# Shortening the tail before each RMS norm: last projection in output order, split token sums, halved output stores

A Trainium2 kernel in Tile, reviewed for correctness before it was run.

## The reference

~~~python
import math
import jax, jax.numpy as jnp
from jax import lax
import numpy as np
D_MODEL = 1024
BATCH = 1
SEQ = 128
DEPTH = 2
DEC_BATCH = 1
DEC_SEQ = 256
PAST_LEN = 128
GRID_W = 64
D_FF = 2816
S5_WIDTH = 512
S5_GROUP = 16
S5_GROUPS = S5_WIDTH // S5_GROUP
S5_STATE = 64
CONV_WIDTH = 256
CONV_K = 31
SG_WIDTH = 256
SG_CHUNK = 128
SG_HEADS = 4
SG_HEAD_DIM = SG_WIDTH // SG_HEADS
N_BRANCH = 3
IN_COLS = S5_WIDTH + 2 * CONV_WIDTH + 2 * SG_WIDTH
N_MOD = 9
EPS = 1e-6
kernel_name = 'hybrid_s5_conv_sgmlp_diffusion_step'
def _rmsnorm(x, g):
    xf = x.astype(jnp.float32)
    y = xf * lax.rsqrt(jnp.mean(xf * xf, axis=-1, keepdims=True) + EPS)
    return (y * g.astype(jnp.float32)).astype(x.dtype)
def _layernorm(x, g, b):
    xf = x.astype(jnp.float32)
    mu = jnp.mean(xf, axis=-1, keepdims=True)
    var = jnp.mean(jnp.square(xf - mu), axis=-1, keepdims=True)
    y = (xf - mu) * lax.rsqrt(var + EPS)
    return (y * g.astype(jnp.float32) + b.astype(jnp.float32)).astype(x.dtype)
def _swiglu(h, w1, w2):
    g, u = jnp.split(h @ w1, 2, axis=-1)
    return (jax.nn.silu(g) * u) @ w2
def _cmul(ar, ai, br, bi):
    return ar * br - ai * bi, ar * bi + ai * br
def _ssm_combine(e1, e2):
    a1r, a1i, b1r, b1i = e1
    a2r, a2i, b2r, b2i = e2
    ar, ai = _cmul(a2r, a2i, a1r, a1i)
    br, bi = _cmul(a2r, a2i, b1r, b1i)
    return ar, ai, br + b2r, bi + b2i
def _s5_direction(u, a_re, a_im, log_dt, b_re, b_im, c_re, c_im, h0, reverse):
    f32 = jnp.float32
    a_re = a_re.astype(f32); a_im = a_im.astype(f32)
    b_re = b_re.astype(f32); b_im = b_im.astype(f32)
    c_re = c_re.astype(f32); c_im = c_im.astype(f32)
    dt = jnp.exp(log_dt.astype(f32))[:, None]
    mag = jnp.exp(a_re * dt)
    abar_r, abar_i = mag * jnp.cos(a_im * dt), mag * jnp.sin(a_im * dt)
    den = a_re * a_re + a_im * a_im
    nr, ni = abar_r - 1.0, abar_i
    qr = (nr * a_re + ni * a_im) / den
    qi = (ni * a_re - nr * a_im) / den
    bbar_r = qr[..., None] * b_re - qi[..., None] * b_im
    bbar_i = qr[..., None] * b_im + qi[..., None] * b_re
    bu_r = jnp.einsum('gph,blgh->blgp', bbar_r, u)
    bu_i = jnp.einsum('gph,blgh->blgp', bbar_i, u)
    first = -1 if reverse else 0
    ir, ii = _cmul(abar_r, abar_i, h0[..., 0].astype(f32), h0[..., 1].astype(f32))
    bu_r = bu_r.at[:, first].add(ir)
    bu_i = bu_i.at[:, first].add(ii)
    ar = jnp.broadcast_to(abar_r, bu_r.shape)
    ai = jnp.broadcast_to(abar_i, bu_i.shape)
    _, _, sr, si = lax.associative_scan(_ssm_combine, (ar, ai, bu_r, bu_i), reverse=reverse, axis=1)
    y = jnp.einsum('ghp,blgp->blgh', c_re, sr) - jnp.einsum('ghp,blgp->blgh', c_im, si)
    last = 0 if reverse else -1
    h_final = jnp.stack([sr[:, last], si[:, last]], axis=-1)
    return y, h_final
def _s5_branch(z, P, l, h0):
    bn, L, _ = z.shape
    zf = z.astype(jnp.float32)
    u = zf.reshape(bn, L, S5_GROUPS, S5_GROUP)
    ys, hs = [], []
    for d, rev in ((0, False), (1, True)):
        y, hT = _s5_direction(u, P['s5_a_re'][l, d], P['s5_a_im'][l, d], P['s5_log_dt'][l, d],
                              P['s5_b_re'][l, d], P['s5_b_im'][l, d],
                              P['s5_c_re'][l, d], P['s5_c_im'][l, d], h0[:, d], rev)
        ys.append(y)
        hs.append(hT)
    y = (ys[0] + ys[1]).reshape(bn, L, S5_WIDTH) + P['s5_d'][l].astype(jnp.float32) * zf
    y = jax.nn.gelu(y)
    y = y * jax.nn.sigmoid(y @ P['s5_w_glu'][l].astype(jnp.float32))
    return y.astype(z.dtype), jnp.stack(hs, axis=1)
def _conv_branch(z, P, l):
    a, b = jnp.split(z, 2, axis=-1)
    g = a * jax.nn.sigmoid(b)
    w = P['conv_w'][l].astype(g.dtype)[:, None, :]
    y = lax.conv_general_dilated(g, w, window_strides=(1,), padding=[(CONV_K // 2, CONV_K // 2)],
                                 dimension_numbers=('NWC', 'WIO', 'NWC'),
                                 feature_group_count=CONV_WIDTH)
    y = y + P['conv_b'][l]
    y = _layernorm(y, P['conv_ln_g'][l], P['conv_ln_b'][l])
    return jax.nn.silu(y)
def _sgmlp_branch(z, P, l):
    bn, L, _ = z.shape
    z = jax.nn.gelu(z)
    u, v = jnp.split(z, 2, axis=-1)
    v = _layernorm(v, P['sg_ln_g'][l], P['sg_ln_b'][l])
    v = v.reshape(bn, L // SG_CHUNK, SG_CHUNK, SG_HEADS, SG_HEAD_DIM)
    s = jnp.einsum('hqk,bnkhc->bnqhc', P['sg_w'][l], v) + P['sg_b'][l].T[None, None, :, :, None]
    return u * s.reshape(bn, L, SG_WIDTH)
def _mixer(h, P, l, h0):
    z = h @ P['w_in'][l]
    z_a, z_b, z_c = jnp.split(z, [S5_WIDTH, S5_WIDTH + 2 * CONV_WIDTH], axis=-1)
    y_a, h_final = _s5_branch(z_a, P, l, h0)
    y_b = _conv_branch(z_b, P, l)
    y_c = _sgmlp_branch(z_c, P, l)
    gates = jax.nn.sigmoid(h @ P['w_gate'][l] + P['b_gate'][l])
    g_a, g_b, g_c = jnp.split(gates, N_BRANCH, axis=-1)
    merged = (g_a * (y_a @ P['w_br_a'][l]) + g_b * (y_b @ P['w_br_b'][l])
              + g_c * (y_c @ P['w_br_c'][l]))
    return merged @ P['w_out'][l], h_final
def _layer(x, cond, P, l, h0):
    mod = (jax.nn.silu(cond) @ P['w_mod'][l] + P['b_mod'][l]).reshape(cond.shape[0], N_MOD, 1, D_MODEL)
    sh1, sc1, gt1, sh2, sc2, gt2, sh3, sc3, gt3 = [mod[:, i] for i in range(N_MOD)]
    h = _rmsnorm(x, P['norm_g'][l, 0]) * (1.0 + sc1) + sh1
    x = x + 0.5 * gt1 * _swiglu(h, P['ffn_w1'][l, 0], P['ffn_w2'][l, 0])
    h = _rmsnorm(x, P['norm_g'][l, 1]) * (1.0 + sc2) + sh2
    y, h_final = _mixer(h, P, l, h0)
    x = x + gt2 * y
    h = _rmsnorm(x, P['norm_g'][l, 2]) * (1.0 + sc3) + sh3
    x = x + 0.5 * gt3 * _swiglu(h, P['ffn_w1'][l, 1], P['ffn_w2'][l, 1])
    return x, h_final
def _grid_pos_embed(n_tokens, dim):
    rows = n_tokens // GRID_W
    rr, cc = jnp.meshgrid(jnp.arange(rows, dtype=jnp.float32), jnp.arange(GRID_W, dtype=jnp.float32), indexing='ij')
    quarter = dim // 4
    omega = 1.0 / (10000.0 ** (jnp.arange(quarter, dtype=jnp.float32) / quarter))
    def emb(p):
        ang = p.reshape(-1)[:, None] * omega[None, :]
        return jnp.concatenate([jnp.sin(ang), jnp.cos(ang)], axis=-1)
    return jnp.concatenate([emb(rr), emb(cc)], axis=-1)
def setup_inputs(seed: int = 0) -> dict:
    key = jax.random.key(seed)
    ks = jax.random.split(key, 40)
    f32 = jnp.float32
    def nrm(k, shape, s):
        return jax.random.normal(k, shape, f32) * s
    n_idx = jnp.arange(S5_STATE, dtype=f32)
    s5a = (DEPTH, 2, S5_GROUPS, S5_STATE)
    s5b = (DEPTH, 2, S5_GROUPS, S5_STATE, S5_GROUP)
    s5c = (DEPTH, 2, S5_GROUPS, S5_GROUP, S5_STATE)
    return {
        'x_prompt': nrm(ks[0], (BATCH, SEQ, D_MODEL), 1.0),
        'x_sample': nrm(ks[1], (DEC_BATCH, DEC_SEQ, D_MODEL), 1.0),
        'state_ssm': nrm(ks[2], (DEC_BATCH, DEPTH, 2, S5_GROUPS, S5_STATE, 2), 0.1),
        'c': nrm(ks[3], (DEC_BATCH, D_MODEL), 1.0),
        'c_ctx': nrm(ks[4], (D_MODEL,), 1.0),
        'w_mod': nrm(ks[5], (DEPTH, D_MODEL, N_MOD * D_MODEL), 0.5 * D_MODEL ** -0.5),
        'b_mod': nrm(ks[6], (DEPTH, N_MOD * D_MODEL), 0.02),
        'norm_g': 1.0 + nrm(ks[7], (DEPTH, 3, D_MODEL), 0.02),
        'ffn_w1': nrm(ks[8], (DEPTH, 2, D_MODEL, 2 * D_FF), D_MODEL ** -0.5),
        'ffn_w2': nrm(ks[9], (DEPTH, 2, D_FF, D_MODEL), D_FF ** -0.5),
        'w_in': nrm(ks[10], (DEPTH, D_MODEL, IN_COLS), D_MODEL ** -0.5),
        'w_gate': nrm(ks[11], (DEPTH, D_MODEL, N_BRANCH * D_MODEL), D_MODEL ** -0.5),
        'b_gate': nrm(ks[12], (DEPTH, N_BRANCH * D_MODEL), 0.02),
        's5_a_re': -0.5 + nrm(ks[13], s5a, 0.01),
        's5_a_im': math.pi * n_idx + nrm(ks[14], s5a, 0.01),
        's5_log_dt': jax.random.uniform(ks[15], (DEPTH, 2, S5_GROUPS), f32, math.log(1e-3), math.log(1e-1)),
        's5_b_re': nrm(ks[16], s5b, (2 * S5_GROUP) ** -0.5),
        's5_b_im': nrm(ks[17], s5b, (2 * S5_GROUP) ** -0.5),
        's5_c_re': nrm(ks[18], s5c, S5_STATE ** -0.5),
        's5_c_im': nrm(ks[19], s5c, S5_STATE ** -0.5),
        's5_d': nrm(ks[20], (DEPTH, S5_WIDTH), 1.0),
        's5_w_glu': nrm(ks[21], (DEPTH, S5_WIDTH, S5_WIDTH), S5_WIDTH ** -0.5),
        'w_br_a': nrm(ks[22], (DEPTH, S5_WIDTH, D_MODEL), S5_WIDTH ** -0.5),
        'conv_w': nrm(ks[23], (DEPTH, CONV_K, CONV_WIDTH), CONV_K ** -0.5),
        'conv_b': nrm(ks[24], (DEPTH, CONV_WIDTH), 0.02),
        'conv_ln_g': 1.0 + nrm(ks[25], (DEPTH, CONV_WIDTH), 0.02),
        'conv_ln_b': nrm(ks[26], (DEPTH, CONV_WIDTH), 0.02),
        'w_br_b': nrm(ks[27], (DEPTH, CONV_WIDTH, D_MODEL), CONV_WIDTH ** -0.5),
        'sg_ln_g': 1.0 + nrm(ks[28], (DEPTH, SG_WIDTH), 0.02),
        'sg_ln_b': nrm(ks[29], (DEPTH, SG_WIDTH), 0.02),
        'sg_w': nrm(ks[30], (DEPTH, SG_HEADS, SG_CHUNK, SG_CHUNK), SG_CHUNK ** -0.5),
        'sg_b': 1.0 + nrm(ks[31], (DEPTH, SG_HEADS, SG_CHUNK), 0.02),
        'w_br_c': nrm(ks[32], (DEPTH, SG_WIDTH, D_MODEL), SG_WIDTH ** -0.5),
        'w_out': nrm(ks[33], (DEPTH, D_MODEL, D_MODEL), D_MODEL ** -0.5),
        'final_g': 1.0 + nrm(ks[34], (D_MODEL,), 0.02),
    }
def reference(x_prompt, x_sample, state_ssm, c, c_ctx, w_mod, b_mod, norm_g, ffn_w1, ffn_w2,
              w_in, w_gate, b_gate, s5_a_re, s5_a_im, s5_log_dt, s5_b_re, s5_b_im, s5_c_re, s5_c_im,
              s5_d, s5_w_glu, w_br_a, conv_w, conv_b, conv_ln_g, conv_ln_b, w_br_b,
              sg_ln_g, sg_ln_b, sg_w, sg_b, w_br_c, w_out, final_g):
    P = dict(w_mod=w_mod, b_mod=b_mod, norm_g=norm_g, ffn_w1=ffn_w1, ffn_w2=ffn_w2,
             w_in=w_in, w_gate=w_gate, b_gate=b_gate, s5_a_re=s5_a_re, s5_a_im=s5_a_im,
             s5_log_dt=s5_log_dt, s5_b_re=s5_b_re, s5_b_im=s5_b_im, s5_c_re=s5_c_re, s5_c_im=s5_c_im,
             s5_d=s5_d, s5_w_glu=s5_w_glu, w_br_a=w_br_a, conv_w=conv_w, conv_b=conv_b,
             conv_ln_g=conv_ln_g, conv_ln_b=conv_ln_b, w_br_b=w_br_b, sg_ln_g=sg_ln_g,
             sg_ln_b=sg_ln_b, sg_w=sg_w, sg_b=sg_b, w_br_c=w_br_c, w_out=w_out)
    xc = x_prompt
    h_zero = jnp.zeros((x_prompt.shape[0], 2, S5_GROUPS, S5_STATE, 2), jnp.float32)
    ctx_states = []
    for l in range(DEPTH):
        xc, h_final = _layer(xc, c_ctx[None, :], P, l, h_zero)
        ctx_states.append(h_final)
    y_prompt = _rmsnorm(xc, final_g)
    new_state_ssm = jnp.stack(ctx_states, axis=1)
    xs = x_sample + _grid_pos_embed(x_sample.shape[1], D_MODEL).astype(x_sample.dtype)[None]
    for l in range(DEPTH):
        xs, _ = _layer(xs, c, P, l, state_ssm[:, l])
    y_sample = _rmsnorm(xs, final_g)
    return (y_prompt, y_sample, new_state_ssm)
_first_inputs = setup_inputs
def setup_inputs(seed=0):
    import zlib
    import numpy as np
    out = dict(_first_inputs(seed))
    spreads = {}
    factors = {'state_ssm': 7.45,
     'norm_g': 3.028,
     'b_gate': 8.0,
     's5_a_re': 4.46,
     's5_c_re': 5.996,
     's5_c_im': 6.057,
     'conv_b': 8.0,
     'conv_ln_g': 8.0,
     'conv_ln_b': 8.0,
     'sg_ln_g': 8.0,
     'sg_ln_b': 8.0,
     'sg_b': 8.0,
     'final_g': 2.823}
    for name, (base, spread) in spreads.items():
        noise = np.random.default_rng([zlib.crc32(name.encode()), seed]).standard_normal(out[name].shape)
        drawn = base * np.exp(spread * noise) if base else spread * noise
        out[name] = __import__('jax').numpy.asarray(drawn.astype(out[name].dtype))
    for name, factor in factors.items():
        out[name] = (out[name] * factor).astype(out[name].dtype)
    return out
_narrow_inputs = setup_inputs
def setup_inputs(seed=0):
    out = dict(_narrow_inputs(seed))
    wider = {'s5_a_re': 4.75,
     'conv_ln_g': 9.83,
     'conv_ln_b': 10.3,
     'sg_ln_g': 3.16,
     'sg_ln_b': 3.28,
     'sg_b': 3.29,
     'final_g': 3.14}
    for name, times in wider.items():
        mean = out[name].mean()
        out[name] = (mean + times * (out[name] - mean)).astype(out[name].dtype)
    return out
_drawn_inputs = setup_inputs
def setup_inputs(seed=0):
    import zlib
    import numpy as np
    out = dict(_drawn_inputs(seed))
    spreads = {}
    factors = {}
    for name, (base, spread) in spreads.items():
        noise = np.random.default_rng([zlib.crc32(name.encode()), seed]).standard_normal(out[name].shape)
        drawn = base * np.exp(spread * noise) if base else spread * noise
        out[name] = __import__('jax').numpy.asarray(drawn.astype(out[name].dtype))
    for name, factor in factors.items():
        out[name] = (out[name] * factor).astype(out[name].dtype)
    return out
~~~

## The kernel before

This version passed the check below.

Parts that the change does not touch are left out, as marked.

~~~python
import math
from collections import deque
from functools import partial
from contextlib import ExitStack, nullcontext
import concourse.bass as bass
import concourse.tile as tile
from concourse import mybir
from concourse._compat import with_exitstack
from concourse.masks import make_identity
F32 = mybir.dt.float32
F32R = mybir.dt.float32r
I32 = mybir.dt.int32
AF = mybir.ActivationFunctionType
ALU = mybir.AluOpType
PSUM = bass.MemoryType.PSUM
DRAM = bass.MemoryType.DRAM
P = 128
DEPTH = 2
D = 1024
KD = D // P
NCTX = 128
NLAT = 256
NT = NCTX + NLAT
NX = NT + 2
SEGS = ((0, 0, NCTX), (1, NCTX, NT))
GRID_W = 64
DFF = 2816
FT = DFF // P
CHUNKS = ((0, 8), (8, 16), (16, 22))
NMOD = 9
EPS = 1e-6
G = 32
H = 16
PS = 64
TC = 8
CC = NCTX // TC
CL = NLAT // TC
NCH = CC + CL
EC = CC + 1
EL = CL + 1
NE = EC + EL
CONV_K = 31
PADW = CONV_K // 2
CW = NT + 3 * PADW
CO = CW - 2 * PADW
WU = 1024
MG = 1536
TWO_PI = 2.0 * math.pi
GELU_A = 0.044715
GELU_S = 2.0 * math.sqrt(2.0 / math.pi)
@with_exitstack
def hybrid_step(ctx: ExitStack, tc: tile.TileContext, I, pos_r, pos_c, y_prompt, y_sample, new_state):
# ... lines 53 to 55 left out
    cst = ctx.enter_context(tc.tile_pool(name="cst", bufs=1))
    wrp = ctx.enter_context(tc.tile_pool(name="wrp", bufs=3))
    whp = ctx.enter_context(tc.tile_pool(name="whp", bufs=3))
    hp = ctx.enter_context(tc.tile_pool(name="hp", bufs=1))
    ap_ = ctx.enter_context(tc.tile_pool(name="ap", bufs=9))
    tp = ctx.enter_context(tc.tile_pool(name="tp", bufs=2))
    mx = ctx.enter_context(tc.tile_pool(name="mx", bufs=1))
    sp = ctx.enter_context(tc.tile_pool(name="sp", bufs=1))
    ps_mm = ctx.enter_context(tc.tile_pool(name="ps_mm", bufs=4, space=PSUM))
    ps_ax = ctx.enter_context(tc.tile_pool(name="ps_ax", bufs=2, space=PSUM))
    ps_tb = ctx.enter_context(tc.tile_pool(name="ps_tb", bufs=2, space=PSUM))
    drm = ctx.enter_context(tc.tile_pool(name="drm", bufs=1, space=DRAM))
    def mm_bank():
        return ps_mm.tile([P, 512], F32, tag="mm", name="mm")
    def ax_bank():
        return ps_ax.tile([P, 512], F32, tag="ax", name="ax")
    def tb_bank():
        return ps_tb.tile([P, 512], F32, tag="tb", name="tb")
    def tmp(name, n=NT):
        if n <= 16:
            return tp.tile([P, n], F32, tag="tiny", name=name, bufs=8)
        return tp.tile([P, n], F32, tag="t", name=name, bufs=8)
    def c4(shape, name):
        return sp.tile(shape, F32, tag="c4", name=name, bufs=5)
    def c3(shape, name):
        return sp.tile(shape, F32, tag="c3", name=name, bufs=5)
    def c2(shape, name):
        return sp.tile(shape, F32, tag="c2", name=name, bufs=7)
    def m6(shape, name, dt=F32):
        return mx.tile(shape, dt, tag="m6", name=name, bufs=4)
    def s1(shape, name):
        return sp.tile(shape, F32, tag="s1", name=name, bufs=7)
# ... lines 88 to 105 left out
    ident = cst.tile([P, P], F32, tag="ident", name="ident")
    make_identity(nc, ident)
    ones = cst.tile([P, P], F32, tag="ones", name="ones")
    pool.memset(ones, 1.0)
    eps_t = cst.tile([P, 1], F32, tag="eps", name="eps_t")
    pool.memset(eps_t, EPS)
    def transpose(out, in_, rows):
        pe.transpose(out, in_, ident[:rows, :rows])
    early = {"on": True}
    def ahead():
        return nullcontext() if early["on"] else tc.high_priority()
    def wraw(src, kt, ncol):
        raw = wrp.tile([P, WU], F32, tag="wr", name="wr")
        with ahead():
            nc.sync.dma_start(
                raw[:, : kt * ncol].rearrange("p (k c) -> p k c", c=ncol),
                src.rearrange("(k p) c -> p k c", p=P),
            )
        return raw
    def emit_unit(src, later=None):
        kt, ncol = src.shape[0] // P, src.shape[1]
        raw = wraw(src, kt, ncol)
        n = kt * ncol
        hi = whp.tile([P, WU], F32R, tag="wh", name="wh")
        lo = whp.tile([P, WU], F32R, tag="wl", name="wl")
        if later is None:
            with (ahead() if early["on"] else tc.high_priority(10)):
                split(raw[:, :n], hi[:, :n], lo[:, :n])
        else:
            act.activation(hi[:, :n], raw[:, :n], AF.Copy)
            for a in (slice(0, ncol), slice(ncol, n)):
                later.append(partial(sub, lo[:, a], raw[:, a], hi[:, a].bitcast(F32)))
        return (
            hi[:, :n].rearrange("p (k c) -> p k c", c=ncol),
            lo[:, :n].rearrange("p (k c) -> p k c", c=ncol),
        )
    LOOK = 2
    seq = []
    ready = []
    state = {"i": 0}
    def prefetch(i):
        while len(ready) <= min(i, len(seq) - 1):
            ready.append(emit_unit(seq[len(ready)]))
    def next_unit(src):
        i = state["i"]
        state["i"] = i + 1
        assert str(seq[i]) == str(src), (i, seq[i], src)
        prefetch(i + LOOK)
        u = ready[i]
        ready[i] = None
        return u
    def proj_srcs(srcs):
        n = srcs[0].shape[0] // P
        return [s[k0 * P : k1 * P, :] for k0, k1 in kparts(n) for s in srcs]
    def mm3(out, w, x, k, cols, first, last):
        wh, wl = w
        xh, xl = x
        pe.matmul(out, wh[:, k, cols], xh, start=first, stop=False)
        pe.matmul(out, wh[:, k, cols], xl, start=False, stop=False)
        pe.matmul(out, wl[:, k, cols], xh, start=False, stop=last)
        if small:
            for fn in small.popleft():
                fn()
    small = deque()
    def flush():
        while small:
            for fn in small.popleft():
                fn()
    def mcols(m):
        return slice(m * P, (m + 1) * P)
    tracks = []
    def track(gen, rate, start=0):
        tracks.append([gen, rate, -start * rate])
    def tick():
        flush()
        for t in list(tracks):
# ... lines 182 to 189 left out
    def drain():
# ... lines 191 to 193 left out
        tracks.clear()
    def kparts(n):
        return [(k, min(k + 4, n)) for k in range(0, n, 4)]
    def proj(srcs, xs, nt=NT, kfirst=False, between=None):
        n = srcs[0].shape[0] // P
        out = [(mm_bank(), mm_bank()) for _ in srcs]
        for k0, k1 in kparts(n):
            for s, o in zip(srcs, out):
                u = next_unit(s[k0 * P : k1 * P, :])
                if kfirst:
                    order = [(k, m) for k in range(k0, k1) for m in range(2)]
                else:
                    order = [(k, m) for m in range(2) for k in range(k0, k1)]
                for k, m in order:
                    mm3(o[m][:, :nt], u, xs[k], k - k0, mcols(m), k == 0, k == n - 1)
                    if between and m:
                        between()
                tick()
        return out if len(srcs) > 1 else out[0]
    x = [cst.tile([P, NT], F32, tag=f"x{k}", name=f"x{k}") for k in range(KD)]
    tok = {}
    def load_tokens():
        posr = tmp("posr", 4 * (NLAT // GRID_W)).rearrange("p (k r) -> p k r", k=4)
        posc = tmp("posc", 4 * GRID_W).rearrange("p (k c) -> p k c", k=4)
        raws = []
        for t in range(3):
            raw = c4([P, D], "xraw")
            src = I["x_prompt"][0] if t == 0 else I["x_sample"][0, (t - 1) * P : t * P, :]
            nc.sync.dma_start(raw, src)
            raws.append(raw)
        nc.scalar.dma_start(posr, pos_r)
        nc.scalar.dma_start(posc, pos_c)
        tok["x"] = raws, posr, posc
    def tokens(k):
        raws, posr, posc = tok["x"]
        b = mm_bank()
        for t in range(3):
            transpose(b[:, t * P : (t + 1) * P], raws[t][:, k * P : (k + 1) * P], P)
# ... lines 232 to 242 left out
    def vector_rows(l, q):
# ... lines 244 to 258 left out
        ):
            src = (I[nm] if nm == "final_g" else I[nm][l]).rearrange(pat, p=P)
            q.dma_start(rows[r0 : r0 + src.shape[0], :], src)
            r0 += src.shape[0]
        return rows, rows2
    def load_vectors(l, rows, rows2):
        b = ax_bank()
        transpose(b[:, :P], rows, P)
        pv = cst.tile([P, P], F32, tag=f"pv{l}", name=f"pv{l}")
# ... lines 268 to 271 left out
        bm = cst.tile([P, 76], F32, tag=f"bm{l}", name=f"bm{l}")
# ... lines 273 to 276 left out
    silu_c = cst.tile([P, KD, 32], F32, tag="silu_c", name="silu_c")
# ... lines 278 to 288 left out
    mod_t = [cst.tile([P, 72, 2], F32, tag=f"mod{l}", name=f"mod{l}") for l in range(DEPTH)]
    sc_t = [[cst.tile([P, KD, 2], F32, tag=f"sc{l}{i}", name=f"sc{l}{i}") for i in range(3)] for l in range(DEPTH)]
    gt_t = [[cst.tile([P, KD, 2], F32, tag=f"gt{l}{i}", name=f"gt{l}{i}") for i in range(3)] for l in range(DEPTH)]
    def band_products(b, k, raw, w):
        for s in range(4):
            pe.matmul(
# ... lines 295 to 297 left out
                start=(k == 0),
                stop=(k == KD - 1),
                skip_group_check=True,
            )
    def mod_half(l, half):
        c0 = half * 512
        part = I["w_mod"][l][:, : 2 * D].rearrange("r (a b c) -> r a b c", a=2, b=2)[:, :, half, :]
        def load(k):
            raw = c4([P, WU], "modw") if k > 3 else m6([P, WU], "modw")
            with ahead():
                nc.sync.dma_start(raw.rearrange("p (a c) -> p a c", a=2), part[k * P : (k + 1) * P])
            return raw
        loaded = [load(k) for k in range(KD)]
        yield
        b = ax_bank()
        for k in range(KD):
            band_products(b, k, loaded[k], 256)
            yield
        yield from mod_out(l, b, [c0, c0 + 256, D + c0, D + c0 + 256], 256)
        norm_scale(l, 0, 4 * half, 4 * half + 4)
    def mod_cols(l, c0, c1, early_loads=True):
        steps = [(c, min(MG, c1 - c), k) for c in range(c0, c1, MG) for k in range(0, KD, 2)]
        def load(c, n, k0):
            raws = []
            for k in (k0, k0 + 1):
                raw = m6([P, n], "modw")
                with ahead():
                    nc.sync.dma_start(raw, I["w_mod"][l][k * P : (k + 1) * P, c : c + n])
                raws.append(raw)
            return raws
        nxt = load(*steps[0]) if early_loads else None
        yield
        for i, (c, n, k0) in enumerate(steps):
            raws = nxt if early_loads else load(c, n, k0)
            if early_loads and i + 1 < len(steps):
                nxt = load(*steps[i + 1])
            yield
            if k0 == 0:
                b = ax_bank()
            for j in range(2):
                band_products(b, k0 + j, raws[j], n // 4)
            yield
            if k0 == KD - 2:
                yield from mod_out(l, b, [c + s * (n // 4) for s in range(4)], n // 4)
                mod_done(l, c, n)
    def mod_done(l, c0, n):
        for i in range(NMOD):
            if c0 < (i + 1) * D <= c0 + n:
                if i % 3 == 1:
                    norm_scale(l, i // 3)
                elif i % 3 == 2:
                    gate_scale(l, i // 3)
    pick = cst.tile([P, 2, 32], F32, tag="pick", name="pick")
    pool.memset(pick, 0.0)
    for s_ in range(2):
        pool.memset(pick[:, s_, s_ : s_ + 1], 1.0)
    def mod_wide(l, c0, n=WU):
        acc = [c4([P, WU], f"macc{s}") for s in range(2)]
        for k in range(KD):
            raw = m6([P, WU], "modw")
            nc.sync.dma_start(raw, I["w_mod"][l][k * P : (k + 1) * P, c0 : c0 + WU])
            for s in range(2):
                if k == 0:
                    act.activation(acc[s], raw, AF.Copy, scale=silu_c[:, k, s : s + 1])
                else:
                    stt(acc[s], raw, silu_c[:, k, s : s + 1], acc[s])
                yield
        w = WU // 4
        b = ax_bank()
        for i in range(2):
            for s in range(4):
                pe.matmul(
                    b[32 * s : 32 * s + 32, :w],
                    pick[:, i, :],
                    acc[i][:, s * w : (s + 1) * w],
                    start=(i == 0),
                    stop=(i == 1),
                    skip_group_check=True,
                )
        yield
        yield from mod_out(l, b, [c0 + s * w for s in range(4)], w)
        mod_done(l, c0, n)
        yield
    def mod_out(l, b, starts, w):
        nb = w // P
        ev = sp.tile([P, 512], F32, tag="c2", name="modev", bufs=7)
        act.activation(ev[:, :w], b[:, :w], AF.Copy)
        yield
        b2 = ax_bank()
        for j in range(nb):
            transpose(b2[:, j * P : (j + 1) * P], ev[:, j * P : (j + 1) * P], P)
        src = b2[:, :w].rearrange("p (b s r) -> p b s r", s=4, r=32)
        for s, c0 in enumerate(starts):
            j0 = c0 // P
            bias = bm_t[l][:, j0 : j0 + nb].unsqueeze(2).to_broadcast([P, nb, 2])
            add(mod_t[l][:, j0 : j0 + nb, :], src[:, :, s, 0:2], bias)
    def mod_vec(l, i):
        return mod_t[l][:, 8 * i : 8 * i + 8, :]
    def norm_scale(l, i, k0=0, k1=KD):
        g = pv_t[l][:, 8 * i + k0 : 8 * i + k1].unsqueeze(2).to_broadcast([P, k1 - k0, 2])
        stt(sc_t[l][i][:, k0:k1, :], mod_vec(l, 3 * i + 1)[:, k0:k1, :], 1.0, g, op0=ALU.add, op1=ALU.mult)
    def gate_scale(l, i):
        ts_(gt_t[l][i], mod_vec(l, 3 * i + 2), 1.0 if i == 1 else 0.5)
    def token_sums(b, parts):
        for t, part in enumerate(parts):
            for r in range(0, P, 32):
                pe.matmul(
                    b[r : r + 32, t : t + 1],
                    part[:, r : r + 32],
                    ones[:, 0:1],
                    start=True,
                    stop=True,
                    skip_group_check=True,
                )
    class Stats:
        def __init__(self):
            self.acc = None
            self.std = tmp("std", 4)
            self.loaded = False
        def on(self, m):
            sq = tmp("sq")
            act.activation(sq, x[m], AF.Square)
            if m == 0:
                self.acc = sq
            else:
                nacc = tmp("sqacc") if m == 1 else self.acc
                add(nacc, self.acc, sq)
                self.acc = nacc
            if m == 4 and not self.loaded:
                self.preload(sq)
        def preload(self, t):
            act.activation(self.std[:, 3:4], t[:, 0:1], AF.Sqrt, bias=eps_t)
            self.loaded = True
        def finish(self, b):
            token_sums(b, [self.acc[:, t * P : (t + 1) * P] for t in range(3)])
            act.activation(self.std[:, :3], b[:, :3], AF.Sqrt, bias=eps_t, scale=1.0 / D)
            self.rstd = tmp("rstd", 4)
            dve.reciprocal(self.rstd, self.std)
    def diag_rows(cols):
        dg = tmp("diag")
        for t in range(3):
            ts_(dg[:, t * P : (t + 1) * P], ident, cols[:, t : t + 1])
        return dg
    def bcast_diag(dg):
        b = ax_bank()
        pe.matmul(b[:, :NT], ones, dg, start=True, stop=True)
        return b
    class Lead:
        def __init__(self, l, i):
            self.sh = mod_vec(l, 3 * i)
            self.sc = sc_t[l][i]
            self.st = Stats()
            self.xs = []
            self.hs = []
        def raw(self):
            k = len(self.xs)
            hi = ap_.tile([P, NX], F32R, tag="ah", name="xh")
            lo = ap_.tile([P, NX], F32R, tag="al", name="xl")
            dve.tensor_copy(hi[:, NT:], self.sh[:, k, :])
            sub(lo[:, NT:], self.sh[:, k, :], hi[:, NT:].bitcast(F32))
            for s, a, e in SEGS:
# ... lines 459 to 462 left out
                )
            self.xs.append((hi, lo))
        def steps(self):
            self.st.finish(ax_bank())
# ... lines 467 to 473 left out
            for k in range(KD):
# ... lines 475 to 477 left out
                hi = hp.tile([P, NT], F32R, tag=f"hh{k}", name=f"hh{k}")
                lo = hp.tile([P, NT], F32R, tag=f"hl{k}", name=f"hl{k}")
# ... lines 480 to 489 left out
        def start(self):
            track(self.steps(), 1.0)
        def proj(self, src):
            return proj([src], self.xs, NX, True)
        def result(self, b):
            t = tmp("ld")
# ... lines 496 to 500 left out
    class First:
# ... lines 502 to 510 left out
        def scale(self, k0):
            for k in range(k0, k0 + 4):
                t = ap_.tile([P, NX], F32, tag="al", name="xr")[:, :NT]
                mul(t, self.rb[:, :NT], x[k])
                self.xr.append(t)
        def half(self, k0, lows=()):
# ... lines 517 to 520 left out
            for k in range(k0, k0 + 4):
                t = self.xr[k]
                hi = hp.tile([P, NT], F32R, tag=f"hh{k}", name=f"hh{k}")
                lo = hp.tile([P, NT], F32R, tag=f"hl{k}", name=f"hl{k}")
# ... lines 525 to 527 left out
                self.hs.append((hi, lo))
                if k > k0:
                    low(k - 1)
                if k - k0 < len(lows):
                    lows[k - k0]()
            low(k0 + 3)
    def residual(l, i, m, b):
        for s, a, e in SEGS:
            stt(x[m][:, a:e], b[:, a:e], gt_t[l][i][:, m, s : s + 1], x[m][:, a:e])
    def a_pair():
        hi = ap_.tile([P, NX], F32R, tag="ah", name="ah")
        lo = ap_.tile([P, NX], F32R, tag="al", name="al")
        return hi[:, :NT], lo[:, :NT]
    def ffn_srcs(l, j):
        w1 = I["ffn_w1"][l, j]
        w2 = I["ffn_w2"][l, j]
        for c0, c1 in CHUNKS:
            for f in range(c0, c1, 2):
                gu = [w1[:, f * P : (f + 2) * P], w1[:, DFF + f * P : DFF + (f + 2) * P]]
                if f == 0 and (l, j) == (0, 0):
                    yield from proj_srcs(gu)
                else:
                    for s in gu:
                        yield from proj_srcs([s])
            for n in range(4):
                yield from proj_srcs([w2[c0 * P : c1 * P, n * 2 * P : (n + 1) * 2 * P]])
    def ffn(l, j, i, ld, nxt, more=None):
        w1 = I["ffn_w1"][l, j]
        w2 = I["ffn_w2"][l, j]
        lead = 0 if more else 4
        if lead:
            ld.start()
        for ci, (c0, c1) in enumerate(CHUNKS):
            acts = []
            for f in range(c0, c1, 2):
                gu = [w1[:, f * P : (f + 2) * P], w1[:, DFF + f * P : DFF + (f + 2) * P]]
                sg = []
                av = []
                if f == 0 and more:
                    bg, bu = proj(gu, ld.hs, NT, True, more)
                else:
                    bg = ld.proj(gu[0]) if f < lead else proj([gu[0]], ld.hs)
                    bu = None
                for m in range(2):
# ... lines 572 to 579 left out
                if bu is None:
                    bu = ld.proj(gu[1]) if f == 0 else proj([gu[1]], ld.hs, kfirst=f == 2)
                for m in range(2):
                    if f < lead - 2:
                        t, sh = ld.result(bu[m])
                        for s, a, e in SEGS:
                            stt(t[:, a:e], t[:, a:e], sh[:, s : s + 1], sg[m][:, a:e], op0=ALU.add, op1=ALU.mult)
                    else:
                        t = tmp("av")
                        mul(t, bu[m][:, :NT], sg[m])
                    av.append(t)
                for m in range(2):
                    hl = a_pair()
                    split(av[m], *hl)
                    acts.append(hl)
            last = ci == len(CHUNKS) - 1
            final = isinstance(nxt, Final)
            for n in range(4):
                if final and last and n == 2:
                    track(nxt.steps(), 1.0)
                bs = proj([w2[c0 * P : c1 * P, n * 2 * P : (n + 1) * 2 * P]], acts)
                if last and n == 2 and not final:
                    drain()
                for m in range(2):
                    residual(l, i, 2 * n + m, bs[m])
                    if last:
                        nxt.st.on(2 * n + m)
                        if n >= 2 or final:
                            nxt.raw()
        if not final:
            while len(nxt.xs) < KD:
                nxt.raw()
    ms_d = [drm.tile([P, G, 2, P], F32, tag=f"ms{l}", name=f"ms{l}") for l in range(DEPTH)]
    my_d = [drm.tile([P, G, 2, P], F32, tag=f"my{l}", name=f"my{l}") for l in range(DEPTH)]
    k_d = [drm.tile([G, H, 15, H], F32, tag=f"kd{l}", name=f"kd{l}") for l in range(DEPTH)]
    mi_d = [drm.tile([P, G, P], F32, tag=f"mi{l}", name=f"mi{l}") for l in range(DEPTH)]
    rot_d = [drm.tile([P, 4, 2, G // 4, NE], F32, tag=f"rot{l}", name=f"rot{l}") for l in range(DEPTH)]
    rho_d = [drm.tile([P, 4, G // 4, NE], F32, tag=f"rhod{l}", name=f"rhod{l}") for l in range(DEPTH)]
    px_d = [drm.tile([P, 2, 2, TC, G], F32, tag=f"px{l}", name=f"px{l}") for l in range(DEPTH)]
    NG = DEPTH * G
    rho = cst.tile([P, NG], F32, tag="rho", name="rho")
    q_t = cst.tile([P, 2, NG], F32, tag="q_t", name="q_t")
    e8 = cst.tile([P, 2, NG], F32, tag="e8", name="e8")
    LO, HI = slice(0, PS), slice(PS, P)
    def cmul(o_r, o_i, a, b, shape, alloc):
        t1 = alloc(shape, "cm1")
        t2 = alloc(shape, "cm2")
        mul(t1, a[0], b[0])
        mul(t2, a[1], b[1])
        sub(o_r, t1, t2)
        t3 = alloc(shape, "cm1")
        t4 = alloc(shape, "cm2")
        mul(t3, a[0], b[1])
        mul(t4, a[1], b[0])
        add(o_i, t3, t4)
    def cmul_steps(o_r, o_i, a, b, shape, alloc):
        t1 = alloc(shape, "cm1")
        t2 = alloc(shape, "cm2")
        mul(t1, a[0], b[0])
        mul(t2, a[1], b[1])
        yield
        sub(o_r, t1, t2)
        t3 = alloc(shape, "cm1")
        t4 = alloc(shape, "cm2")
        mul(t3, a[0], b[1])
        yield
# ... lines 646 to 649 left out
    MAGIC = 12582912.0
    def exp_(out, a, w):
# ... lines 652 to 661 left out
        ts_(pp, rr, cf[0], cf[1], op0=ALU.mult, op1=ALU.add)
        for n, c_ in enumerate(cf[2:]):
            mul(pp, pp, rr)
            ts_(pp, pp, c_, op0=ALU.add)
# ... lines 666 to 679 left out
    def s5_params(raw, ldt):
# ... lines 681 to 709 left out
        mul(y, r, r)
        def horner(acc, cf):
            ts_(acc, y, cf[0], cf[1], op0=ALU.mult, op1=ALU.add)
            for n, c_ in enumerate(cf[2:]):
                mul(acc, acc, y)
                ts_(acc, acc, c_, op0=ALU.add)
                if n % 3 == 2:
                    yield
# ... lines 718 to 757 left out
        for w in range(2):
            px = c4([P, DEPTH, 2, TC, G], "px")
            for i in range(2):
                for rows, ix in ((LO, lo_i[w]), (HI, hi_i[w])):
                    src = pw[rows, i, ix, :].rearrange("p n (l g) -> p l n g", l=DEPTH)
                    for l in range(DEPTH):
                        act.activation(px[rows, l, i], src[:, l], AF.Copy)
            for l in range(DEPTH):
                q.dma_start(px_d[l][:, w], px[:, l])
# ... lines 767 to 803 left out
    GB = 8
    GS = 4
    def s5_tables(l):
# ... lines 807 to 829 left out
        for gb in range(G // GB):
# ... lines 831 to 939 left out
            yield
    def gelu_sig(t, src):
        act.activation(t, src, AF.Square, scale=math.sqrt(GELU_A))
        stt(t, t, 1.0, src, op0=ALU.add, op1=ALU.mult)
        act.activation(t, t, AF.Sigmoid, scale=GELU_S)
    def cols(w, c0):
        return w[:, c0 : c0 + 2 * P]
    def jc(v):
        return v.rearrange("p (j c) -> p j c", j=TC)
    LAST = [
# ... lines 950 to 967 left out
    def mixer(l, ld, nxt):
# ... lines 969 to 977 left out
        zd = drm.tile([G, H, TC, NCH], F32, tag=f"z_d{l}", name="z_d")
        yd = drm.tile([NT, G * H], F32, tag=f"y_d{l}", name="y_d")
# ... lines 980 to 995 left out
        U = m6([P, G, NCH], "U")
# ... lines 997 to 1020 left out
        def to_state(q):
            d = st5[q]
            gs = slice(q * GB, (q + 1) * GB)
            XS = c3([P, 2, GB, NE], "m_xs")
# ... lines 1025 to 1263 left out
        TOK = (0, NCTX + PADW, NCTX + PADW + P)
# ... lines 1265 to 1274 left out
        def conv_scale():
            cst_["cn"] = []
            for m in range(2):
                cn = tmp("cn")
                for a, c0, n in ((0, 0, NCTX), (NCTX, NCTX + PADW, NLAT)):
                    mul(cn[:, a : a + n], cst_["rb"][:, a : a + n], cv[m][:, c0 : c0 + n])
                act.activation(cn, cn, AF.Identity, scale=pv[:, 54 + m : 55 + m], bias=pv[:, 56 + m : 57 + m])
                s = tmp("cs")
                act.activation(s, cn, AF.Sigmoid)
                cst_["cn"].append((cn, s))
        def conv_out():
            ybt = m6([P, 4, NT], "yb", F32R)
            for m, (cn, s) in enumerate(cst_["cn"]):
                mul(cn, cn, s)
                hl = ybt[:, 2 * m], ybt[:, 2 * m + 1]
# ... lines 1290 to 1342 left out
        track(side(), 1.0)
        bu = ld.proj(cols(w_in, 1024))
        for m in range(2):
            t, sh = ld.result(bu[m])
            for s, a, e in SEGS:
                act.activation(t[:, a:e], t[:, a:e], AF.Identity, bias=sh[:, s : s + 1])
            us.append(t)
        b3 = [mm_bank(), mm_bank(), ax_bank()]
        for k0, k1 in kparts(KD):
            wh, wl = next_unit(cols(w_in, 1280)[k0 * P : k1 * P, :])
            for k in range(k0, k1):
                for t in range(3):
                    c = slice(t * P, (t + 1) * P)
                    hh_, hl_ = hs[k]
                    o = b3[t][:, : 2 * P]
                    pe.matmul(o, hh_[:, c], wh[:, k - k0, :], start=(k == 0), stop=False)
                    pe.matmul(o, hl_[:, c], wh[:, k - k0, :], start=False, stop=False)
                    pe.matmul(o, hh_[:, c], wl[:, k - k0, :], start=False, stop=(k == KD - 1))
            tick()
        v = c3([P, 3, 2 * P], "v")
        sg["v"] = v
        for t in range(3):
            act.activation(v[:, t, :], b3[t][:, : 2 * P], AF.Copy)
        bb2 = proj([cols(w_in, 768)], hs)
        sig = []
        for m in range(2):
# ... lines 1369 to 1373 left out
            sig.append(s)
        ba = proj([cols(w_in, 512)], hs)
        for m in range(2):
            pad = pads[m]
            c0 = 2 * PADW + NCTX
            mul(pad[:, PADW : PADW + NCTX], ba[m][:, :NCTX], sig[m][:, :NCTX])
            mul(pad[:, c0 : c0 + NLAT], ba[m][:, NCTX:NT], sig[m][:, NCTX:])
        def gate(br, n):
            bs = proj([cols(w_gate, br * D + n * 2 * P)], hs)
            out = []
            for m in range(2):
                i = br * KD + 2 * n + m
                out.append((bs[m][:, :NT], pv[:, 24 + i : 25 + i]))
            return out
        acc = [None] * KD
        for n in range(4):
            gts = []
            for src, bias in gate(2, n):
                gt = tmp("gt")
                with tc.high_priority():
                    act.activation(gt, src, AF.Sigmoid, bias=bias)
                gts.append(gt)
            bs = proj([cols(I["w_br_c"][l], n * 2 * P)], ycs)
            for m in range(2):
                i = 2 * n + m
                acc[i] = ap_.tile([P, NT], F32, tag="ah" if i < 4 else "al", name="acc")
                mul(acc[i], bs[m][:, :NT], gts[m])
        gbs = []
        for n in range(4):
            if n % 2 == 0:
                gbt = m6([P, 4, NT], "gate_b")
            for m, (src, bias) in enumerate(gate(1, n)):
                gt = gbt[:, 2 * (n % 2) + m]
                with tc.high_priority():
                    act.activation(gt, src, AF.Sigmoid, bias=bias)
                gbs.append(gt)
        terms = [2] * KD
        merged = [None] * KD
        def merge(m, bank, g):
            with tc.high_priority():
                mul(g, bank, g)
            add(acc[m], acc[m], g)
            terms[m] -= 1
            if terms[m] == 0:
                hi = hp.tile([P, NT], F32R, tag=f"hh{m}", name=f"hh{m}")
                lo = hp.tile([P, NT], F32R, tag=f"hl{m}", name=f"hl{m}")
                split(acc[m], hi, lo)
                merged[m] = hi, lo
        gts = []
        yfs = []
        for op, n in LAST:
            if op == "gate":
                banks = gate(0, n)
                for bank, bias in banks:
# ... lines 1428 to 1430 left out
                    gts.append(gt)
            elif op == "glu":
                bs = proj([cols(I["s5_w_glu"][l], n * 2 * P)], yas)
                for m in range(2):
                    s = tmp("cs")
                    act.activation(s, bs[m][:, :NT], AF.Sigmoid)
                    y = ygs[2 * n + m]
                    mul(y, y, s)
                    hl = a_pair()
                    split(y, *hl)
                    yfs.append(hl)
            else:
                bs = proj([cols(I["w_br_" + op][l], n * 2 * P)], yfs if op == "a" else ybs)
                for m in range(2):
                    i = 2 * n + m
                    merge(i, bs[m][:, :NT], gts[i] if op == "a" else gbs[i])
        drain()
        first = proj([cols(I["w_out"][l], n * 2 * P) for n in range(2)], merged)
        for n in range(4):
            bs = first[n] if n < 2 else proj([cols(I["w_out"][l], n * 2 * P)], merged)
            for m in range(2):
                residual(l, 1, 2 * n + m, bs[m])
                nxt.st.on(2 * n + m)
                nxt.raw()
    def mod_wides(l, c0, c1):
        for c in range(c0, c1, WU):
            yield from mod_wide(l, c)
    def tables(l):
        if l == 0:
            yield from s5_params(*s5_params_in(nc.gpsimd))
        yield from s5_tables(l)
    for l in range(DEPTH):
        seq += list(ffn_srcs(l, 0)) + list(mixer_srcs(l)) + list(ffn_srcs(l, 1))
    class Final:
        def __init__(self):
            self.st = Stats()
            self.xo = []
        def raw(self):
            k = len(self.xo)
            t = hp.tile([P, NT], F32, tag=f"hh{k}", name=f"xo{k}")
            ts_(t, x[k], pv_t[0][:, 120 + k : 121 + k])
            self.xo.append(t)
        def turn(self, ks, banks):
            for t, b in enumerate(banks):
                for k in ks:
                    transpose(b[:, (k % 4) * P : (k % 4 + 1) * P], self.xo[k][:, t * P : (t + 1) * P], P)
        def steps(self):
            yield
            self.lo = [ax_bank(), ax_bank(), tb_bank()]
            self.turn(range(4), self.lo)
            yield
            self.hi = [tb_bank(), mm_bank(), mm_bank()]
            yield
            self.turn((4, 5), self.hi)
            yield
        def out(self):
            self.st.finish(mm_bank())
            self.turn((6, 7), self.hi)
            for t in range(3):
                o = wrp.tile([P, D], F32, tag="wr", name=f"yo{t}")
                r = self.st.rstd[:, t : t + 1]
                ts_(o[:, :512], self.lo[t], r)
                act.activation(o[:, 512:], self.hi[t], AF.Copy, scale=r)
                dst = y_prompt[0] if t == 0 else y_sample[0, (t - 1) * P : t * P, :]
                (nc.sync if t != 1 else nc.scalar).dma_start(dst, o)
    crow = cond_rows()
    load_tokens()
    rows0 = vector_rows(0, nc.gpsimd)
    ld = First()
    mods = mod_half(0, 0)
    with tc.manual_schedule(engines={mybir.EngineType.Activation, mybir.EngineType.DVE, mybir.EngineType.SP}):
        load_cond(crow)
        ld.st.preload(ones)
        for k in range(KD):
            tokens(k)
            if k:
                ld.st.on(k - 1)
        ld.st.on(KD - 1)
        for k in range(5):
            next(mods)
        ld.root()
        next(mods)
        load_vectors(0, *rows0)
# ... lines 1514 to 1520 left out
        ld.half(0, lows)
        prefetch(1)
        rest = mod_half(0, 1)
        next(rest)
# ... lines 1525 to 1533 left out
    def other_vectors():
        rows1 = vector_rows(1, nc.sync)
        yield
        load_vectors(1, *rows1)
        yield
    second = second_half()
    parts = deque((0, 0, 1, 2, 1, 2, 3, 1))
    def more():
        for _ in range(parts.popleft() if parts else 0):
            next(second)
    track(settled(), 1.0, 2)
# ... lines 1545 to 1564 left out
_INS = [
    "x_prompt", "x_sample", "state_ssm", "c", "c_ctx", "w_mod", "b_mod", "norm_g", "ffn_w1", "ffn_w2",
    "w_in", "w_gate", "b_gate", "s5_a_re", "s5_a_im", "s5_log_dt", "s5_b_re", "s5_b_im", "s5_c_re", "s5_c_im",
    "s5_d", "s5_w_glu", "w_br_a", "conv_w", "conv_b", "conv_ln_g", "conv_ln_b", "w_br_b",
    "sg_ln_g", "sg_ln_b", "sg_w", "sg_b", "w_br_c", "w_out", "final_g",
]
_OUTS = [
# ... lines 1572 to 1586 left out
def kernel(**inputs):
# ... lines 1588 to 1594 left out
    for name in _INS:
        a = _np.ascontiguousarray(inputs[name])
        arrays[f"in_{name}_dram"] = a
        ins[name] = nc.dram_tensor(
            f"in_{name}_dram", a.shape, _mybir.dt.from_np(a.dtype), kind="ExternalInput"
        ).ap()
    for name, a in zip(("pos_r", "pos_c"), _positions()):
        arrays[f"in_{name}_dram"] = a
        pos.append(nc.dram_tensor(f"in_{name}_dram", a.shape, F32, kind="ExternalInput").ap())
    for i, (shape, dtype) in enumerate(_OUTS):
        dt = _mybir.dt.from_np(_np.dtype(dtype))
        args.append(nc.dram_tensor(f"out_{i}_dram", shape, dt, kind="ExternalOutput").ap())
# ... lines 1607 to 1611 left out
~~~

## The change

The change cuts the latency between the last projection of a stage and the norm that follows it. `proj_last` holds both weight units and finishes output tile 0 before tile 1, so the first residual can start while the second tile is still multiplying. `Stats` no longer adds the eighth square on a vector engine; `finish` hands the running sum and the last square to the tensor engine, which adds them in PSUM. The final output is stored in two halves per token block, so the first half leaves while the second is being scaled.

~~~diff
--- before.py
+++ after.py
@@ -145,13 +145,13 @@
     state = {"i": 0}
     def prefetch(i):
         while len(ready) <= min(i, len(seq) - 1):
             ready.append(emit_unit(seq[len(ready)]))
-    def next_unit(src):
+    def next_unit(src, look=LOOK):
         i = state["i"]
         state["i"] = i + 1
         assert str(seq[i]) == str(src), (i, seq[i], src)
-        prefetch(i + LOOK)
+        prefetch(i + look)
         u = ready[i]
         ready[i] = None
         return u
     def proj_srcs(srcs):
@@ -209,8 +209,19 @@
                     if between and m:
                         between()
                 tick()
         return out if len(srcs) > 1 else out[0]
+    def proj_last(src, xs):
+        n = src.shape[0] // P
+        out = mm_bank(), mm_bank()
+        parts = kparts(n)
+        us = [next_unit(src[k0 * P : k1 * P, :], LOOK - i) for i, (k0, k1) in enumerate(parts)]
+        for m in range(2):
+            for u, (k0, k1) in zip(us, parts):
+                for k in range(k0, k1):
+                    mm3(out[m][:, :NT], u, xs[k], k - k0, mcols(m), k == 0, k == n - 1)
+            tick()
+        return out
     x = [cst.tile([P, NT], F32, tag=f"x{k}", name=f"x{k}") for k in range(KD)]
     tok = {}
     def load_tokens():
         posr = tmp("posr", 4 * (NLAT // GRID_W)).rearrange("p (k r) -> p k r", k=4)
@@ -397,17 +408,17 @@
         g = pv_t[l][:, 8 * i + k0 : 8 * i + k1].unsqueeze(2).to_broadcast([P, k1 - k0, 2])
         stt(sc_t[l][i][:, k0:k1, :], mod_vec(l, 3 * i + 1)[:, k0:k1, :], 1.0, g, op0=ALU.add, op1=ALU.mult)
     def gate_scale(l, i):
         ts_(gt_t[l][i], mod_vec(l, 3 * i + 2), 1.0 if i == 1 else 0.5)
-    def token_sums(b, parts):
+    def token_sums(b, parts, first=True, last=True):
         for t, part in enumerate(parts):
             for r in range(0, P, 32):
                 pe.matmul(
                     b[r : r + 32, t : t + 1],
                     part[:, r : r + 32],
                     ones[:, 0:1],
-                    start=True,
-                    stop=True,
+                    start=first,
+                    stop=last,
                     skip_group_check=True,
                 )
     class Stats:
         def __init__(self):
@@ -418,19 +429,22 @@
             sq = tmp("sq")
             act.activation(sq, x[m], AF.Square)
             if m == 0:
                 self.acc = sq
-            else:
+            elif m < KD - 1:
                 nacc = tmp("sqacc") if m == 1 else self.acc
                 add(nacc, self.acc, sq)
                 self.acc = nacc
+            else:
+                self.last = sq
             if m == 4 and not self.loaded:
                 self.preload(sq)
         def preload(self, t):
             act.activation(self.std[:, 3:4], t[:, 0:1], AF.Sqrt, bias=eps_t)
             self.loaded = True
         def finish(self, b):
-            token_sums(b, [self.acc[:, t * P : (t + 1) * P] for t in range(3)])
+            for i, v in enumerate((self.acc, self.last)):
+                token_sums(b, [v[:, t * P : (t + 1) * P] for t in range(3)], i == 0, i == 1)
             act.activation(self.std[:, :3], b[:, :3], AF.Sqrt, bias=eps_t, scale=1.0 / D)
             self.rstd = tmp("rstd", 4)
             dve.reciprocal(self.rstd, self.std)
     def diag_rows(cols):
@@ -596,9 +610,10 @@
             final = isinstance(nxt, Final)
             for n in range(4):
                 if final and last and n == 2:
                     track(nxt.steps(), 1.0)
-                bs = proj([w2[c0 * P : c1 * P, n * 2 * P : (n + 1) * 2 * P]], acts)
+                src = w2[c0 * P : c1 * P, n * 2 * P : (n + 1) * 2 * P]
+                bs = proj_last(src, acts) if last and n == 3 else proj([src], acts)
                 if last and n == 2 and not final:
                     drain()
                 for m in range(2):
                     residual(l, i, 2 * n + m, bs[m])
@@ -1446,9 +1461,10 @@
                     merge(i, bs[m][:, :NT], gts[i] if op == "a" else gbs[i])
         drain()
         first = proj([cols(I["w_out"][l], n * 2 * P) for n in range(2)], merged)
         for n in range(4):
-            bs = first[n] if n < 2 else proj([cols(I["w_out"][l], n * 2 * P)], merged)
+            src = cols(I["w_out"][l], n * 2 * P)
+            bs = first[n] if n < 2 else proj([src], merged) if n < 3 else proj_last(src, merged)
             for m in range(2):
                 residual(l, 1, 2 * n + m, bs[m])
                 nxt.st.on(2 * n + m)
                 nxt.raw()
@@ -1488,12 +1504,13 @@
             self.turn((6, 7), self.hi)
             for t in range(3):
                 o = wrp.tile([P, D], F32, tag="wr", name=f"yo{t}")
                 r = self.st.rstd[:, t : t + 1]
+                dst = y_prompt[0] if t == 0 else y_sample[0, (t - 1) * P : t * P, :]
                 ts_(o[:, :512], self.lo[t], r)
+                nc.sync.dma_start(dst[:, :512], o[:, :512])
                 act.activation(o[:, 512:], self.hi[t], AF.Copy, scale=r)
-                dst = y_prompt[0] if t == 0 else y_sample[0, (t - 1) * P : t * P, :]
-                (nc.sync if t != 1 else nc.scalar).dma_start(dst, o)
+                (nc.sync if t < 2 else nc.scalar).dma_start(dst[:, 512:], o[:, 512:])
     crow = cond_rows()
     load_tokens()
     rows0 = vector_rows(0, nc.gpsimd)
     ld = First()
~~~

## The check

The check is the build for the chip, then a run in the instruction-level simulator with its race detector on. The run must end, and the outputs must be finite and agree with the reference within bounds. The ways it can end:

A. it passes
B. a data race: two accesses to the same memory (SBUF, PSUM or DRAM) that nothing orders, a PSUM bank conflict among them
C. a semaphore race: a wait that different increments can meet, or an increment or clear that is not ordered with a wait and can change what the wait sees
D. deadlock or hang: instructions wait on each other for ever, whether the build finds the cycle, the simulator stops, or the run times out
E. NaN or inf turns up in an output or on the way
F. wrong values: finite, but they differ from the reference by more than the check allows
G. a read of memory that was never written or still holds another tile's data, or an access out of bounds
H. the build refuses the kernel: no space, an operand or instruction that the hardware rules do not allow, or a check of the builder such as low-precision accumulation
I. the chip stops the program with an error

## The review, before the run

**Least trust: PSUM accumulation in `token_sums`.** `finish` now calls it twice on one bank, for `(self.acc, self.last)`, with `start=first`, `stop=last`. Each call loops over t in 0..2 and, inside that, r in 0, 32, 64, 96, writing `b[r : r + 32, t : t + 1]`. Three columns of one bank therefore share each quadrant.

The Trainium skill's PSUM page says that a matmul with the first flag clears the written-bits of the whole 2 KiB bank on the quadrants it writes. A later matmul without the flag adds where the bit is set and overwrites where it is clear.

Bits per quadrant, in issue order:
- Pass 1, t=0, start: all clear, then column 0 set.
- Pass 1, t=1, start: column 0 cleared, column 1 set.
- Pass 1, t=2, start: columns 0 and 1 cleared, column 2 set.
- Pass 2, t=0, no start: bit clear, so it overwrites. Column 0 holds only the sum of `self.last`.
- Pass 2, t=1: the same loss.
- Pass 2, t=2: bit set, so it adds correctly.

Token blocks 0 (prompt) and 1 (first half of the sample) keep 128 of 1024 squared features. `scale=1.0 / D` stays, so the mean square is about one eighth and `rstd` about 2.8 times too large. Block 2 is right.

Every norm that goes through `finish` is affected, including the last, whose `rstd` scales `y_prompt` and half of `y_sample` directly. That error is far beyond any rounding bound.

The old code put the same three starts in a quadrant. It was safe because each column was complete after one matmul. `band_products` and `mod_wide` keep one group per quadrant, so they are no precedent. `skip_group_check=True` silences the group check, so no refusal from it is expected.

**Finite or not.** The sum of the last square is positive and EPS is added, so the root and reciprocal stay finite. Column 3 of `std` is still written by `preload`. No NaN and no unwritten read.

**Weight slots in `proj_last`.** Both uses have two parts (6 and 8 k-tiles). The calls prefetch to i+2 and (i+1)+1, the same index. Units i, i+1 and i+2 fill the three `wh`/`wl` slots. The next `next_unit` emits i+3 and i+4, whose slots come from i and i+1, both read by then in program order. At the end of `seq`, `min(i, len(seq) - 1)` clamps. The order of units matches `seq`. No cycle.

**Matmul groups in `proj_last`.** Each m has its own bank, starts at k=0 and stops at k=n-1. Safe.

**Ticks.** There are two ticks per call, as with two parts before. `Final.steps` still gets four over n=2 and n=3. `xo[4]` and `xo[5]` exist before `self.turn((4, 5), self.hi)`. The four `mm` banks cover two outputs plus two of `hi`; `finish(mm_bank())` waits for a residual read, as before.

**Slots of `t`.** `self.last` keeps one more of eight slots until `finish`. `Lead.steps` calls `finish` before allocating `diag`, so no deadlock.

**Output stores.** `o[:, :512]` and `o[:, 512:]` are disjoint; each store follows its producer and the destinations do not overlap. Tile dependencies order them.

**Races and semaphores.** All are generated by the framework. PE writes to `b` precede the ACT read through the tile dependency.

Chances: A 6%, B 1%, C 0.5%, D 3%, E 1%, F 86%, G 1%, H 1%, I 0.5%.

Forecast: F.

## The result

The version gave wrong values.

~~~text
output 0 (1, 128, 1024): relative error 2.747e+00 (under 2e-2 is asked for); farthest at (0, 75, 847): 80.1242904663086 for 8.20236587524414
output 1 (1, 256, 1024): relative error 1.780e+00 (under 2e-2 is asked for); farthest at (0, 11, 687): -67.72330474853516 for -7.551783084869385
output 2 (1, 2, 2, 32, 64, 2): relative error 2.157e+00 (under 2e-2 is asked for); farthest at (0, 1, 1, 4, 0, 0): 2.4847640991210938 for -0.10957181453704834
~~~

## Why

The fault is in two edits that meet in one PSUM bank. `token_sums` gained `start=first,` and `stop=last,`. `Stats.finish` now calls it twice on the same `b`:

`for i, v in enumerate((self.acc, self.last)):`
`token_sums(b, [v[:, t * P : (t + 1) * P] for t in range(3)], i == 0, i == 1)`

Each call loops over t outside and r inside, writing `b[r : r + 32, t : t + 1]`. Every 32-partition quadrant therefore holds three accumulation groups, one per column. All three are open from the first call until the second.

By the Trainium skill's PSUM page, a starting matmul clears the written-bits of the whole 2 KiB bank on the quadrants it touches, not only those of its own column. A matmul without the flag then adds where the bit is set and overwrites where it is clear. In each quadrant, in code order:

1. First call, t=0: bits cleared, column 0 written.
2. First call, t=1: column 0's bit cleared, column 1 written.
3. First call, t=2: column 1's bit cleared, column 2 written.
4. Second call, t=0 and t=1: bits clear, so `self.last` replaces the sums of `self.acc`.
5. Second call, t=2: bit set, so it adds.

Columns 0 and 1 keep one feature tile of eight, 128 squares of 1024, while `scale=1.0 / D` still divides by 1024. If the tiles carry similar energy, `rstd` is about sqrt(8), or 2.8 times, too large. Column 0 is the prompt and column 1 is sample tokens 0 to 127. EPS is added before the root, so its reciprocal stays finite, and the errors printed are finite.

The message fits. The farthest element of output 0 is in the prompt, and that of output 1 is at token 11, in column 1's range. Their ratios, about 9.8 and 9.0, exceed 2.8. Earlier norms go through `finish` as well and feed wrong activations forward, and the eighth tile's share of the energy varies from token to token. Output 2, the prompt state, lies behind `Lead.steps`, which calls `self.st.finish(ax_bank())`.

The old code also put three starts in a quadrant. Each column was then complete after one matmul, so a later clearing of its bit cost nothing. `mod_wide` accumulates with the same `skip_group_check=True`, but has only one group per quadrant.

No repair is shown. A small one is one line in `token_sums`: `start=first and t == 0,` (not run). Only the first matmul in each quadrant then clears. Columns 1 and 2 find clear bits and overwrite in the first call, and all three add in the second. By the rule above this cures the accumulation, provided the matmuls are issued in this order. Alternatively, issue both matmuls of one column and quadrant back to back, so that each group ends before the next starts (not run).

By reading, `proj_last`, the `look` argument and the split output stores have nothing to do with it. No run isolates them, so the evidence does not exclude a second fault there. It also does not show the instruction order actually emitted, or how much each norm contributes.

## On a chip

Yes. The skill's PSUM page reports the same behaviour measured on trn2: a second group's start in the same bank and quadrant makes the first group's next matmul overwrite its partial sum, and no error is raised. By that account this fault gives wrong numbers and no error on a chip; no run of the kernel on a chip is shown.

## The review in hindsight

The review named both the cause and the letter. The deciding step was to list the written-bits of one quadrant in issue order over both calls: "Pass 2, t=0, no start: bit clear, so it overwrites." It then explained why the old code with the same three starts was safe, and why `mod_wide` is no precedent.

One statement is too short: "Block 2 is right." That holds for the token sum of block 2. The block's activations are still reached by the damage, because the mixer's convolution and the forward S5 scan carry values from earlier sample tokens to later ones. The factor of 2.8 was given for the `rstd` of a single norm; the farthest elements printed have ratios of about 9.8 and 9.0. Neither point affects the forecast.

## What to carry to other kernels

When a single-matmul result becomes a group of several, list every group that shares its PSUM bank and 32-partition quadrant and write down the written-bits after each matmul. Disjoint columns do not protect a group that is still open, because a start clears the whole bank on that quadrant. Check that no start is issued in a bank and quadrant while another group there still has matmuls to come. Where groups must be open together there, one idiom from the PSUM page is that the first matmul issued there carries the flag and the later groups, on disjoint columns, do not. With `skip_group_check=True` on such matmuls, do not count on the group check to catch the mistake: here it surfaced only in the comparison with the reference.
